# A change to a kernel

A Trainium2 kernel in raw Bass. Each change is traced through the code before it is run; then its result is given, and at the end why.

## The inputs

From the reference program:

~~~python
D_MODEL = 1024
BATCH = 1
SEQ = 128
DEPTH = 2
DEC_BATCH = 1
DEC_SEQ = 512
PAST_LEN = 256
GRID_W = 64
HEAD_DIM = 64
W_A = D_MODEL // 4
W_B = D_MODEL // 2
W_C = D_MODEL - W_A - W_B
H_A = W_A // HEAD_DIM
HD_A = HEAD_DIM
RWKV_DECAY_LORA = 64
RWKV_ICLR_LORA = 64
RWKV_GATE_LORA = 128
DECAY_SCALE = 0.606531
H_B = W_B // HEAD_DIM
DV = HEAD_DIM
DK = HEAD_DIM // 2
ROPE_PAIRS = DK // 4
ROPE_BASE = 10000.0
Q_BLOCK = 128
LRU_BW = HEAD_DIM
LRU_BLOCKS = W_C // LRU_BW
CONV_W = 4
CONV_LEFT = 2
LRU_C = 8.0
PEER_HEADS = 8
PEER_N_KEYS = 128
PEER_TOPK = 16
PEER_DQ = 256
N_EXPERTS = PEER_N_KEYS ** 2
PEER_BLOCK = 128
D_IN = 3 * W_A + 3 * W_B + 2 * W_C
SPLIT_POINTS = (W_A, 2 * W_A, 3 * W_A, 3 * W_A + W_B, 3 * W_A + 2 * W_B, 3 * W_A + 3 * W_B, 3 * W_A + 3 * W_B + W_C)
RMS_EPS = 1e-6
GN_EPS = 64e-5
kernel_name = 'hybrid_diffusion_rwkv7_diffattn_rglru_peer_step'
~~~

The reference program's inputs, by name, type and shape:

~~~text
x_prompt: float32 [1, 128, 1024]
x_sample: float32 [1, 512, 1024]
c: float32 [1, 1024]
cache_k: float32 [1, 2, 8, 256, 64]
cache_v: float32 [1, 2, 8, 256, 64]
state_rwkv: float32 [1, 2, 2, 4, 64, 64]
state_lru: float32 [1, 2, 2, 256]
c_ctx: float32 [1024]
mod_w: float32 [2, 1024, 6144]
mod_b: float32 [2, 6144]
norm1_g: float32 [2, 1024]
norm2_g: float32 [2, 1024]
w_in: float32 [2, 1024, 2816]
w_out: float32 [2, 1024, 1024]
rwkv_w0: float32 [2, 2, 256]
rwkv_wA: float32 [2, 2, 1024, 64]
rwkv_wB: float32 [2, 2, 64, 256]
rwkv_a0: float32 [2, 2, 256]
rwkv_aA: float32 [2, 2, 1024, 64]
rwkv_aB: float32 [2, 2, 64, 256]
rwkv_gA: float32 [2, 1024, 128]
rwkv_gB: float32 [2, 128, 256]
rwkv_kk: float32 [2, 256]
rwkv_ka: float32 [2, 256]
rwkv_rk: float32 [2, 4, 64]
rwkv_ln_g: float32 [2, 256]
diff_lq1: float32 [2, 32]
diff_lk1: float32 [2, 32]
diff_lq2: float32 [2, 32]
diff_lk2: float32 [2, 32]
diff_subln_g: float32 [2, 64]
lru_conv_w: float32 [2, 4, 256]
lru_conv_b: float32 [2, 256]
lru_wa: float32 [2, 2, 4, 64, 64]
lru_ba: float32 [2, 2, 256]
lru_wx: float32 [2, 2, 4, 64, 64]
lru_bx: float32 [2, 2, 256]
lru_lambda: float32 [2, 2, 256]
peer_wq: float32 [2, 1024, 2048]
peer_keys: float32 [2, 8, 2, 128, 128]
peer_u: float32 [2, 16384, 1024]
peer_v: float32 [2, 16384, 1024]
final_norm_g: float32 [1024]
~~~

## The kernel

This version passes the check below. Parts that the changes do not touch are left out, as marked.

~~~python
import itertools
from contextlib import ExitStack
import numpy as np
import concourse.bass as bass
from concourse import mybir
F32 = mybir.dt.float32
U32 = mybir.dt.uint32
F32R = mybir.dt.float32r
BF16 = mybir.dt.bfloat16
F16 = mybir.dt.float16
ALU = mybir.AluOpType
ACT = mybir.ActivationFunctionType
# ... lines 13 to 16 left out
NS = 512
NPR = 128
NT = NS + NPR
TILES = NT // P
PAST = 256
# ... lines 22 to 27 left out
CB = 4
DK = 32
CC = 2
DECAY_SCALE = 0.606531
CH = 64
PH = 8
# ... lines 34 to 59 left out
class Counter:
# ... lines 61 to 69 left out
    def then(self, inst):
        self.did(inst)
        self.wait()
# ... lines 73 to 85 left out
        runs = [n for n in nums if n - 1 not in nums]
# ... lines 87 to 100 left out
class LayerVectors:
# ... lines 102 to 119 left out
    def exps(self, act):
# ... lines 121 to 123 left out
        nc.scalar.activation(g.nsp2[:, :], self.v("lam"), ACT.Exp, scale=-1.0).then_inc(self.lam_exp, 1)
        act.wait_ge(self.lam_exp, 1)
        nc.scalar.activation(g.nsp[:, :], g.nsp2[:, :], ACT.Ln, bias=1.0).then_inc(self.sp, 1)
    def scalars(self, ve):
# ... lines 128 to 133 left out
        c.then(ve.tensor_tensor(g.lam[:, 3:4], g.lam[:, 2:3], v("sub"), ALU.mult))
        c.then(ve.tensor_scalar(g.omka[:, :], v("ka"), -1.0, 1.0, ALU.mult, ALU.add))
        ve.wait_ge(self.sp, 1)
        c.then(ve.tensor_scalar(g.nsp[:, :], g.nsp[:, :], -LRU_C, None, ALU.mult))
# ... lines 138 to 147 left out
class Modulation:
    def __init__(self, g, st, weights, out, n, ring, name="mod", places=None, banks=(5, 6, 7)):
        self.g, self.weights, self.out, self.n = g, weights, out, n
# ... lines 151 to 157 left out
    def load(self, sync, pieces):
        for i in pieces:
            for n in (2 * i, 2 * i + 1):
# ... lines 161 to 163 left out
                sync.dma_start(self.ring[:, n % self.R, :, :], self.weights(i)[:, kc:kc + MC, :]).then_inc(self.w_in[n % self.R], 16)
# ... lines 165 to 202 left out
def load_ahead(g, sync, arrived, vec, weights):
    sync.dma_start(g.vec[:, :], vec).then_inc(arrived, 16)
    for n in range(W_RING):
        sync.dma_start(g.first_w[:, n, :, :], weights(n)).then_inc(arrived, 16)
def first_mod_stage(g):
    nc, d = g.nc, g.dram
    loaded, silu, padded, grouped = (g.sem(f"cond_{x}") for x in ("loaded", "silu", "padded", "groups_ready"))
    with ExitStack() as st, nc.Block() as block:
# ... lines 211 to 224 left out
        def _(ve):
            ve.memset(g.scond[:, :, :], 0.0).then_inc(padded, 1)
            ve.memset(g.rms_eps, RMS_EPS)
            for i, eps in enumerate((SUB_EPS, GN_EPS)):
# ... lines 229 to 252 left out
def mod_shifts(g, c, products, first, n, norm):
    v, ve = g.v, c.eng
    c.then(ve.tensor_tensor(g.modT[:, first:first + n, :], products,
# ... lines 256 to 258 left out
    i, name, part = norm
    c.then(ve.tensor_scalar(g.gain[:, i, :, :], g.modT[:, part * KC:(part + 1) * KC, :], 1.0, None, ALU.add))
    c.then(ve.tensor_tensor(g.gain[:, i, :, :], g.gain[:, i, :, :], v(name).unsqueeze(2).broadcast_to([P, KC, 2]), ALU.mult))
LOG_EXP = "natural_log_exp_and_others"
class RootAhead:
# ... lines 264 to 272 left out
    def sum(self, pe, kc):
        pe.wait_ge(self.squared, kc + 1)
        for bank, (a, b) in enumerate(((0, NS), (NS, NT))):
            mm = pe.matmul(self.g.ps[:, self.BANK + bank, 0:b - a], self.g.ones, self.squares[:, kc, a:b], start=(kc == 0), stop=(kc == KC - 1))
# ... lines 277 to 282 left out
def norm_programs(g, st, name, out, gain, shift, squares, low=None, kept=None, roots=None, chunks=None, ahead=False):
    nc = g.nc
    sq_ready, sum_ready, r_ready = (g.sem(f"{name}_{x}") for x in ("squared", "summed", "root"))
# ... lines 286 to 294 left out
    def scalar(act, then=lambda kc: None):
        if not ahead:
# ... lines 297 to 299 left out
            nc.scalar.activation(rs[:, 0, :], rs[:, 1, :], ACT.Exp, scale=-0.5).then_inc(r_ready, 1)
        for kc in range(KC):
            act.wait_ge(scaled, kc + 1)
            for c, (a, b) in enumerate(((0, NS), (NS, NT))):
# ... lines 304 to 309 left out
            then(kc)
    def tensor(pe):
        for kc in range(KC):
            pe.wait_ge(sq_ready, kc + 1)
            for bank, (a, b) in enumerate(((0, NS), (NS, NT))):
                mm = pe.matmul(g.ps[:, bank, 0:b - a], g.ones, squares[:, kc, a:b], start=(kc == 0), stop=(kc == KC - 1))
            mm.then_inc(sum_ready, 1)
    def vector(ve, then=lambda kc: None):
        if not ahead:
            ve.wait_ge(r_ready, 1)
# ... lines 320 to 322 left out
        for kc in range(KC):
# ... lines 324 to 326 left out
            then(kc)
# ... lines 328 to 338 left out
class Recurrence:
    GATE_COLUMN = (5, 7, 10, 12)
    SEQS = ((0, NS), (NS, NT))
# ... lines 342 to 366 left out
    def convolve(self, ve, k, c):
        w = lambda j: self.g.v("convw", 2 * j + c, 2 * j + c + 1)
        x, o = self.g.proj[:, X0 + c, :], self.xc[c]
        k.then(ve.tensor_scalar(o, x, w(2), self.g.v("convb", c, c + 1), ALU.mult, ALU.add))
        for j in (0, 1, 3):
            for a, b in self.SEQS:
                to, of = (slice(a + 2 - j, b), slice(a, b - 2 + j)) if j < 2 else (slice(a, b - 1), slice(a + 1, b))
                i = ve.scalar_tensor_tensor(o[:, to], x[:, of], w(j), o[:, to], ALU.mult, ALU.add)
                if j == 3 and a == NS:
# ... lines 376 to 379 left out
    def gates(self, pe, column):
        for u, first in enumerate(self.GATE_COLUMN):
            q = column - first
            if q in (0, 1):
# ... lines 384 to 388 left out
                for bank, (x, y) in enumerate(self.SEQS):
                    mm = pe.matmul(self.g.ps[:, 2 * PROJ_RING + bank, 0:y - x], self.w[:, q, dr, c, :], self.xc[c][:, x:y], start=True, stop=True)
                mm.then_inc(self.gate_mm, 1)
    def on_scalar(self, act, column, taken, vectors):
# ... lines 393 to 399 left out
        for u, first in enumerate(self.GATE_COLUMN):
# ... lines 401 to 406 left out
        for u, first in enumerate(self.GATE_COLUMN):
# ... lines 408 to 423 left out
        before = [x for x in range(4) if self.GATE_COLUMN[x] + 1 <= self.GATE_COLUMN[u] + (2 if root else 1)]
        roots = [x for x in range(4) if self.GATE_COLUMN[x] + 3 <= self.GATE_COLUMN[u] + (3 if root else 1)]
        return 2 * len(before) + len(roots)
    def on_vector(self, ve, k, column, taken):
# ... lines 428 to 431 left out
        for u, first in enumerate(self.GATE_COLUMN):
# ... lines 433 to 435 left out
            if column == first + 4:
                k.wait()
                ve.wait_ge(self.a_steps, self.a_steps_of(u, True))
                k.then(ve.tensor_tensor(gi, ga, gi, ALU.mult))
                for j, (x, y) in enumerate(self.SEQS):
# ... lines 441 to 446 left out
                e = NT - 1 if dr == 0 else NS
                ve.tensor_copy(self.last[:, dr, c:c + 1], h[:, e:e + 1]).then_inc(self.finished, 1)
                if dr:
                    ve.wait_ge(self.gel, c + 1)
                    ve.wait_ge(self.finished, u + 1)
                    k.then(ve.tensor_tensor(h, h, self.h[u - 1], ALU.add))
                    x = self.g.proj[:, G0 + c, :]
                    k.did(ve.tensor_tensor(x, x, h, ALU.mult))
        for u, first in enumerate(self.GATE_COLUMN):
            c, dr = divmod(u, 2)
            ga, gi, a, h = self.ga[u], self.gi[u], self.a[u], self.h[u]
            if column == first + 2:
                ve.wait_ge(self.a_steps, self.a_steps_of(u, False))
                k.then(ve.tensor_tensor(ga, a, a, ALU.mult))
                k.then(ve.scalar_tensor_tensor(h, ga, 1.0, h, ALU.add, ALU.mult))
                ve.tensor_scalar(ga, h, -1.0, None, ALU.mult).then_inc(self.roots_in, 1)
                k.did(ve.tensor_tensor(gi, gi, self.xc[c], ALU.mult))
def proj_stage(g, l, wb, gb):
# ... lines 465 to 471 left out
    with ExitStack() as st, nc.Block() as block:
        tmp = g.sb(st, "ropetmp", [P, 2, 2, NS])
# ... lines 474 to 479 left out
        cs = g.sb(st, "ropecs", [P, 2, NS])
# ... lines 481 to 483 left out
        def value_slots(i):
            pair = sorted((NPROJ + 2 * i + j) % W for j in range(2))
            return pair, slice(pair[0], pair[1] + 1, pair[1] - pair[0])
        def weights(n):
            if n < NPROJ:
                return d["w_proj"][l, n]
            i = (n - NPROJ) // 2
            at = i * VP + value_slots(i)[0].index(n % W) * P
            return d["w_v"][l, :, :, at:at + P]
# ... lines 493 to 499 left out
        def _(pool):
# ... lines 501 to 503 left out
            for c in range(ROPE):
                if c >= 2:
                    pool.wait_ge(added, c - 1)
                pool.tensor_tensor(tmp[:, 0, c % 2, :], g.proj[:, Q0 + c, 0:NS], cs[:, 0, :], ALU.mult).then_inc(cosd, 1)
        @block.sync
        def _(sync):
            lru.load(sync)
            at = CI["cos"][0]
            sync.dma_start(cs[:, :, :], d["consts"][:, at:at + 2 * NS]).then_inc(loaded, 16)
            sync.dma_start(perm[:, :], d["consts"][:, CI["perm"][0]:CI["perm"][0] + P]).then_inc(loaded, 16)
            for n in range(W, NW):
                sync.wait_ge(w_lo, n - W + 1)
                sync.dma_start(raw[:, n % W, :, :], weights(n)).then_inc(w_in[n % W], 16)
# ... lines 517 to 543 left out
        def _(pe):
# ... lines 545 to 566 left out
            def rotate(c):
# ... lines 568 to 572 left out
                pe.matmul(g.ps[:, 2 * R + c % 2, :], perm[:, :], g.proj[:, Q0 + c, 0:NS], start=True, stop=True).then_inc(rot, 1)
# ... lines 574 to 591 left out
        def _(ve):
# ... lines 593 to 596 left out
            def rotated(c):
                scale = DK ** -0.5 if Q0 + c < B0 else 1.0
# ... lines 599 to 602 left out
                ve.scalar_tensor_tensor(g.proj[:, Q0 + c, 0:NS], tmp[:, 0, c % 2, :], scale, tmp[:, 1, c % 2, :],
# ... lines 604 to 619 left out
            ve.tensor_scalar(g.proj[:, Q0:B0, NS:NT], g.proj[:, Q0:B0, NS:NT], DK ** -0.5, None, ALU.mult)
# ... lines 621 to 628 left out
def head_sums(g, pe, src, ready, done, n_chunks=CA, first_bank=0):
    for c in range(n_chunks):
        pe.wait_ge(ready, c + 1)
        for bank, (a, b) in enumerate(((0, NS), (NS, NT))):
            mm = pe.matmul(g.ps[:, first_bank + 2 * c + bank, 0:b - a], g.bones, src(c)[:, a:b], start=True, stop=True)
        mm.then_inc(done, 1)
MODS_FIRST = 5
def rwkv_prepare(g, l, keep, mod, wb, gb):
# ... lines 637 to 642 left out
    with ExitStack() as st, nc.Block() as block:
# ... lines 644 to 646 left out
        e = g.outT[:, 0:CA + CB, :].rearrange("p (i j) n -> p i j n", i=2)
# ... lines 648 to 651 left out
        def _(sync):
# ... lines 653 to 658 left out
            sync.dma_start(d["new_k"][l], g.proj[:, B0:B0 + CB, NS:NT]).then_inc(out_done, 16)
# ... lines 660 to 662 left out
        def _(pe):
            n = 0
            def sums(lhs, rhs):
# ... lines 666 to 670 left out
                for bank, (x, y) in enumerate(((0, NS), (NS, NT))):
# ... lines 672 to 674 left out
            for q in range(2):
                for dr in range(2):
                    rows = slice(dr * HD, (dr + 1) * HD)
# ... lines 678 to 687 left out
        def _(act):
            for c in range(CC):
                nc.scalar.activation(g.outT[:, CA + CB + c, :], g.proj[:, G0 + c, :], ACT.Copy).then_inc(moved, 1)
            act.wait_ge(moved, CC)
            n = 0
            for q, dst, bias in ((0, lw, "w0"), (1, aa, "a0")):
                for i in range(4):
                    act.wait_ge(zs, n + 1)
                    nc.scalar.activation(dst[:, i, :], g.flat[:, 1024 * (n % 2):1024 * (n % 2) + NT], ACT.Sigmoid,
# ... lines 697 to 724 left out
        def _(ve):
            k = Counter(ve, kks)
            for c in range(CA):
                k.then(ve.tensor_scalar(kk[:, c, :], g.proj[:, K0 + c, :], v("kk", c, c + 1), None, ALU.mult))
# ... lines 729 to 741 left out
            def key_scale(i):
                c, kh = i % CA, g.proj[:, KH0 + i, :]
                k.then(ve.tensor_scalar(kh, aa[:, i, :], v("ka", c, c + 1), g.omka[:, c:c + 1], ALU.mult, ALU.add))
# ... lines 745 to 772 left out
            for i in range(4):
# ... lines 774 to 787 left out
                for a, b in ((0, NS // CH), (NS // CH, NT // CH)):
# ... lines 789 to 791 left out
HOPS = ["pairs", "lower", "square1", "square2", "square3", "square4", "square5", "inverse"]
STATE_HOPS = ["rhs0", "sa0", "state0", "rhs1", "sa1", "state1"]
XWITH = ("square2", "square3", "square4")
XSUMS = (*XWITH, "square5")
SLOTS = TILES * len(HOPS) + len(STATE_HOPS)
UNITS = [(2 * c + j, t) for c in range(CB) for t in (TILES - 1, *range(TILES - 1)) for j in range(2)]
PER_CHUNK = 2 * TILES
KH = 3 * P
KEYS = NS + PAST
# ... lines 801 to 810 stand in the diff
    return 0 <= u < len(UNITS)
def both_halves(u):
    return range(key_halves(u)) if is_unit(u) else ()
assert SLOTS >= LAG + len(UNITS) + 3
def hop_of(slot):
    step, at = divmod(slot, len(HOPS))
    return (step, HOPS[at]) if step < TILES else None
def state_hop_of(slot):
    step, at = divmod(slot - len(HOPS), len(HOPS))
    return (step, at // 3, STATE_HOPS[at][:-1]) if step >= 0 and at < len(STATE_HOPS) else None
def turn_of(slot):
    step, at = divmod(slot, len(HOPS))
    return (step, at - len(STATE_HOPS)) if step < TILES and at >= len(STATE_HOPS) else None
def takes_before(slot):
    return sum(hop_of(k) is not None and hop_of(k)[1] != "square5" for k in range(slot))
def state_takes(step, i, name):
    return 6 * step + 3 * i + ("rhs", "sa", "state").index(name)
# ... lines 828 to 831 left out
def mix_stage(g, l, keep, wb, gb):
# ... lines 833 to 838 left out
    key_in, high, low_done, put, stacked = (g.sem(f"stack_{x}") for x in ("cached_keys_loaded", "high", "low", "put_by", "landed"))
    x_back = g.sem("x_loaded_back")
    state_in = g.sem("scan_state_loaded")
    bt_ready, bt_taken, tok_ready, tok_taken = (
        g.sem(x) for x in ("keys_turned", "turned_keys_taken", "token_products", "token_products_taken"))
    s_ready, m_ready, e_done, r_ready, scaled = (
# ... lines 845 to 849 left out
    with ExitStack() as st, nc.Block() as block:
# ... lines 851 to 864 left out
        p = g.sb(st, "p", [P, 2, 2, KEYS])
        pd = g.sb(st, "pd", [P, 2, 2 * KH])
        pt = g.sb(st, "pt", [P, 2, 2 * KH])
        mx = g.sb(st, "mx", [P, 2, 2])
        sm = g.sb(st, "sm", [P, 2, 4])
        q_stack, k_stack = g.q_stack, g.k_stack
        blocks = [slice(f * CH, (f + 1) * CH) for f in range(2)]
        def tile(step, dr):
            return TILES - 1 if step == TILES - 1 else (step if dr == 0 else NS // P - 1 - step)
# ... lines 874 to 881 left out
        def scores_of(u):
            both = g.flat[:, 512 * S:512 * S + 2 * KEYS].rearrange("p (c n) -> p c n", c=2)
# ... lines 884 to 886 left out
        def half_keys(u, k):
            return slice(k * KH, (k + 1) * KH) if key_halves(u) == 2 else slice(0, P)
        def raw_parts(c):
            return g.proj[:, Q0 + c, 0:NS], g.proj[:, B0 + c, 0:NS], g.kctx[:, c % 2, :]
        def high_parts(c):
            q, k = (g.outT[:, CA + 2, 0:NS], g.outT[:, CA + 3, 0:NS]) if c == 0 else raw_parts(c - 1)[0:2]
# ... lines 893 to 902 stand in the diff
                for part, of, done in ((0, high_parts(c), high), (1, raw_parts(c), low_done)):
# ... lines 904 to 919 stand in the diff
            sync.dma_start(low[:, :, :], d["consts"][:, CI["lowF"][0]:CI["lowF"][0] + 3 * CH]).then_inc(loaded, 16)
            for h in range(2):
                rows = slice(h * HD, (h + 1) * HD)
                sync.dma_start(szc[rows, :, :, :], d["state_rwkv"][l, h]).then_inc(state_in, 16)
            sync.wait_ge(zeroed, 1)
            for h in range(2):
                rows = slice(h * HD, (h + 1) * HD)
                sync.dma_start(sz[rows, :, :, h * HD:(h + 1) * HD], d["state_rwkv"][l, h]).then_inc(state_in, 16)
            for c in range(CB):
                put_by(c)
                if c + 1 < CB:
# ... lines 931 to 934 left out
            for c in range(1, CB):
                stack(c)
            sync.wait_ge(s_ready, CB * PER_CHUNK)
            sync.dma_start(g.xT[:, :, :], d["x_by"]).then_inc(x_back, 16)
            sync.wait_ge(new_state, updates_before(TILES, 0))
            for h in range(2):
                rows = slice(h * HD, (h + 1) * HD)
                sync.dma_start(d["new_rwkv"][l, h], szc[rows, :, :, :]).then_inc(stored, 16)
        @block.tensor
        def _(pe):
# ... lines 945 to 950 left out
            def key_pairs(dr, h, step, bank, at):
                rows, t = slice(h * HD, (h + 1) * HD), tile(step, dr)
# ... lines 953 to 957 left out
            def turn_keys(dr, t):
                for i, src in enumerate((bh, kh)):
                    for c in range(CA):
                        mm = pe.transpose(g.ps[:, A, (2 * i + c) * P:(2 * i + c + 1) * P], src(dr, c, t), g.ident)
                mm.then_inc(bt_ready, 1)
            units = [(dr, c, h, slice(h * HD, (h + 1) * HD)) for dr in range(2) for c in range(CA) for h in range(2)]
            def hop(name, step, added):
                ts = [tile(step, dr) for dr in range(2)]
                if name == "pairs":
                    if step:
                        pe.wait_ge(tok_taken, step)
                        pe.wait_ge(bt_taken, 2 * step)
                    for dr in range(2):
                        for c in range(CA):
                            for f in blocks:
                                for h in range(2):
                                    rows, at = slice(h * HD, (h + 1) * HD), (2 * dr + c) * 2 * CH
# ... lines 975 to 977 left out
                elif name == "lower":
                    for dr in range(2):
                        for c in range(CA):
                            for f in blocks:
                                for h in range(2):
                                    rows, at = slice(h * HD, (h + 1) * HD), (2 * dr + c) * CH
# ... lines 984 to 987 left out
                else:
# ... lines 989 to 1013 left out
                    if name == "inverse":
                        for dr, c, h, rows in units:
                            col = c * P + h * HD
                            for i, f in enumerate(blocks):
# ... lines 1018 to 1020 left out
            def state_hop(step, i, name, dr):
# ... lines 1022 to 1045 left out
                else:
                    pe.wait_ge(bt_taken, 2 * step + 2)
                    to = [slice((2 * dr + c) * CH, (2 * dr + c + 1) * CH) for c in range(CA)]
                    up = [slice(OUT + x.start, OUT + x.stop) for x in to]
                    for c in range(CA):
                        pe.matmul(g.ps[:, D, to[c]], sz[:, dr, c, :], ar[:, dr, c, ts[dr], 1, hs[dr]],
                                  start=(dr == c == 0), stop=False, skip_group_check=True)
                    for c in range(CA):
                        for j in range(2):
                            for h in range(2):
                                rows, at = slice(h * HD, (h + 1) * HD), c * P + h * HD
                                lhs, m = ((rs[hs[dr], at:at + HD], mb), (g.vtok[hs[dr], ts[dr], at:at + HD], mk))[j]
                                mm = pe.matmul(g.ps[rows, D, to[c]], lhs, m[hs[dr], dr, c, h, a1, :],
                                               start=False, stop=(j == 1), skip_group_check=True)
                    for c in range(CA if state_kept(step, i) else 0):
                        for j in range(2):
                            for h in range(2):
                                rows, at = slice(h * HD, (h + 1) * HD), c * P + h * HD
# ... lines 1064 to 1067 left out
            def scores(u):
                h, t = UNITS[u]
                rows = [slice((h % 2) * HD + c * DK, (h % 2) * HD + (c + 1) * DK) for c in range(2)]
                q = [g.proj[r, Q0 + h // 2, t * P:(t + 1) * P] for r in rows]
                keys = lambda r, a, b: g.proj[r, B0 + h // 2, a:b]
                if u:
                    pe.wait_ge(e_done, 2 * u - 1)
                if t == TILES - 1:
                    for c, r in enumerate(rows):
                        if u and c:
                            pe.wait_ge(e_done, 2 * u)
# ... lines 1079 to 1085 stand in the diff
                        at, i = 512 * S + c * KEYS, 2 * (h % 2) + c
                        mm = pe.matmul(g.flat[:, at + x:at + y], q_stack[:, i, t * P:(t + 1) * P], k_stack[:, i, x:y], start=True, stop=True)
                mm.then_inc(s_ready, 1)
            def turn(u, k):
                pe.wait_ge(comb, u + 1)
                if half_count(u, k) >= 2:
# ... lines 1092 to 1099 left out
            def values(u):
                _, t = UNITS[u]
                pe.wait_ge(pt_ready, half_count(u, key_halves(u) - 1))
                n = 1 if t == TILES - 1 else (NS + PAST) // P
                for k in range(n):
                    for v in (u - 1, u):
                        h = UNITS[v][0]
                        col = slice(256 + h * HD, 256 + (h + 1) * HD)
                        if t == TILES - 1:
                            vk = g.vtok[:, t, col]
                        elif k < NS // P:
                            vk = g.vtok[:, k, col]
                        else:
                            vk = g.vctx[:, k - NS // P, h * HD:(h + 1) * HD]
                        base = (h % 2) * HD
                        mm = pe.matmul(g.ps[base:base + HD, W, KH:KH + P], vk, pt[:, v % 2, k * P:(k + 1) * P],
# ... lines 1116 to 1118 left out
            for slot in range(SLOTS):
                u = slot - LAG
                if is_unit(u - 3) and u % 2 == 0:
                    values(u - 3)
                if hop_of(slot):
                    step, name = hop_of(slot)
                    if slot:
                        pe.wait_ge(byv, takes_before(slot))
                    if na:
                        pe.wait_ge(bya, na)
# ... lines 1129 to 1134 stand in the diff
                    state_hop(*state_hop_of(slot), 0)
                if is_unit(u):
                    scores(u)
                if 1 in both_halves(u - 2):
# ... lines 1139 to 1148 stand in the diff
            def exps(u, c):
                act.wait_ge(m_ready, u + 1)
                if u >= 2:
                    act.wait_ge(comb, u - 1)
# ... lines 1153 to 1159 stand in the diff
                act.wait_ge(t_ready, half_count(u, k))
                if u >= 2:
                    act.wait_ge(o_ready, u // 2)
                nc.scalar.activation(pt[:, u % 2, keys], g.ps[:, W, 0:keys.stop - keys.start], ACT.Copy).then_inc(pt_ready, 1)
            def take_keys(step, dr):
                act.wait_ge(bt_ready, 2 * step + dr + 1)
                if step:
                    act.wait_ge(q_ready, 6 * step)
                nc.scalar.activation(bt[:, dr, :, :].rearrange("p i n -> p (i n)"), g.ps[:, A, :], ACT.Copy).then_inc(bt_taken, 1)
# ... lines 1169 to 1181 left out
            def spread(step, i):
                act.wait_ge(new_state, updates_before(step, i) + 1)
                for h in range(2):
                    rows = slice(h * HD, (h + 1) * HD)
# ... lines 1186 to 1188 left out
                    act.wait_ge(put, 16 * 6 * c)
                    act.wait_ge(key_in, 16 * c)
                for raw, hi in zip(raw_parts(c), high_parts(c)):
                    nc.scalar.activation(hi.bitcast(F32R), raw, ACT.Copy).then_inc(high, 1)
            for slot in range(SLOTS):
                if slot in SPLITS:
# ... lines 1195 to 1206 stand in the diff
                        exps(u, c)
                if state_hop_of(slot):
                    step, i, name = state_hop_of(slot)
                    if name == "state" and state_kept(step, i) and (step, i) != (TILES - 1, 1):
                        spread(step, i)
        @block.vector
        def _(ve):
# ... lines 1214 to 1251 left out
            def take_state(step, i, name):
# ... lines 1253 to 1258 left out
                else:
                    if state_kept(step, i):
# ... lines 1261 to 1263 left out
                        o.then(ve.tensor_tensor(szt[:, :, :, :].rearrange("p d c n -> p (d c n)"), szc[:, :, :, :].rearrange("p d c n -> p (d c n)"),
# ... lines 1265 to 1272 left out
                        at = tile(step, dr) * P + half(i, dr) * CH
                        out = g.outT[:, 0:CA, at:at + CH]
                        last = ve.tensor_tensor(out, out, g.ps[:, D, dr * P:(dr + 1) * P].rearrange("p (c n) -> p c n", c=CA), ALU.add)
                        if dr == 0:
                            o.did(last)
                last.then_inc(q_taken, 1)
# ... lines 1279 to 1288 stand in the diff
                    ve.wait_ge(t_ready, half_count(u - 2, key_halves(u - 2) - 1))
                n = flat_probs(u, 0)
                ve.scalar_tensor_tensor(pd[:, u % 2, 0:n.shape[-1]], n, sm[:, u % 2, 2:3], flat_probs(u, 1),
                                        ALU.mult, ALU.add).then_inc(comb, 1)
            def out(u):
                h, t = UNITS[u]
                ve.wait_ge(o_ready, u // 2 + 1)
                ve.tensor_copy(g.outT[:, CA + h // 2, t * P:(t + 1) * P], g.ps[:, W, KH:KH + P]).then_inc(o_taken, 1)
            ve.memset(sz[:, :, :, :], 0.0).then_inc(zeroed, 1)
            o.then(ve.memset(g.outT[:, 0:CA, :], 0.0))
            ve.wait_ge(loaded, 48)
            nx = 0
            for slot in range(SLOTS):
                u = slot - LAG
                if is_unit(u - 3) and u % 2 == 0:
                    out(u - 3)
                if hop_of(slot):
                    step, name = hop_of(slot)
# ... lines 1307 to 1314 stand in the diff
                    take_state(*state_hop_of(slot))
                if is_unit(u - 1):
                    combine(u - 1)
    return stored, x_back
TAIL_RING = 4
TAIL_RAW = 3
TAIL_SUMS = 3
CHUNKS = [CA + CB, CA + CB + 1, *range(CA, CA + CB), *range(CA)]
def tail_stage(g, l, gt, states_stored, x_back):
# ... lines 1324 to 1332 left out
    SQ, REC, BONUS = CA, CA + CB, CA + CB + CA
    with ExitStack() as st, nc.Block() as block:
# ... lines 1335 to 1338 left out
        s = g.proj[:, Q0:Q0 + CB + CA, :]
        bo = g.proj[:, Q0 + CB + CA:Q0 + CB + 2 * CA, :]
        spare = g.proj[:, Q0 + CB + 2 * CA:NPROJ + 1, :].rearrange("p c n -> p (c n)")
# ... lines 1342 to 1363 left out
        def _(pe):
            def sum_heads(n, src):
                for bank, (a, b) in enumerate(((0, NS), (NS, NT))):
                    mm = pe.matmul(g.ps[:, pair(n) + bank, 0:b - a], g.bones, src[:, a:b], start=True, stop=True)
# ... lines 1368 to 1370 left out
            for c in range(CB):
# ... lines 1372 to 1377 left out
            for c in range(CA):
                pe.wait_ge(rec_sq, c + 1)
                pe.wait_ge(logs, CB - CA + c + 1)
                sum_heads(REC + c, s[:, CB + c, :])
            for c in range(CA):
                pe.wait_ge(bonus, c + 1)
                pe.wait_ge(logs, CB + c + 1)
# ... lines 1385 to 1417 left out
        def _(act):
# ... lines 1419 to 1425 left out
            def log(c):
                act.wait_ge(sums, SQ + c + 1)
                i = int(c >= CB)
                nc.scalar.activation(s[:, c, :], flat(SQ + c), ACT.Ln, scale=1.0 / HD, bias=g.eps[:, i:i + 1]).then_inc(logs, 1)
            def root(c):
                act.wait_ge(logs, c + 1)
                nc.scalar.activation(s[:, c, :], s[:, c, :], ACT.Exp, scale=-0.5).then_inc(roots if c < CB else rec_roots, 1)
            nc.scalar.preload_act_table_set("natural_log_exp_and_others")
            for c in range(CB):
                nc.scalar.activation(s[:, c, :], g.outT[:, CA + c, :], ACT.Square).then_inc(sq, 1)
            for c in range(CA):
                act.wait_ge(centred, c + 1)
                nc.scalar.activation(s[:, CB + c, :], g.outT[:, c, :], ACT.Square).then_inc(rec_sq, 1)
# ... lines 1439 to 1444 left out
            for c in range(CA, CB):
# ... lines 1446 to 1448 left out
            for c in range(CB, CB + CA):
                log(c)
            for c in range(CB, CB + CA):
                root(c)
            for c in range(CA, CB):
# ... lines 1454 to 1456 left out
            for c in range(CB):
# ... lines 1458 to 1469 left out
        def _(ve):
# ... lines 1471 to 1478 left out
            def attention(c):
                ve.wait_ge(roots, c + 1)
                x = g.outT[:, CA + c, :]
                ve.scalar_tensor_tensor(x, x, g.lam[:, 3:4], s[:, c, :], ALU.mult, ALU.mult).then_inc(scaled, 1)
# ... lines 1483 to 1498 left out
            for c in range(CA):
                ve.wait_ge(rec_roots, c + 1)
                x = g.outT[:, c, :]
                k.did(ve.scalar_tensor_tensor(x, x, v("lng", c, c + 1), s[:, CB + c, :], ALU.mult, ALU.mult))
# ... lines 1503 to 1505 left out
            for c in range(CA, CB):
# ... lines 1507 to 1511 left out
            for c in range(CA, CB):
# ... lines 1513 to 1516 left out
            for c in range(CA):
                out_low(CC + CB + c)
# ... lines 1519 to 1529 left out
def residual_take(g, part):
    def take(ve, oc, sums):
        for a, b in ((0, H2), (H2, NS), (NS, NT)):
            c, h = int(a >= NS), a // H2
            x = g.xT[:, bass.ds(oc, 1), a:b]
            i = ve.scalar_tensor_tensor(x, sums[:, h:h + 1, a - h * H2:b - h * H2], g.modT[:, bass.ds(part * KC + oc, 1), c], x,
# ... lines 1536 to 1552 left out
    def load(self, sync, n, slot, first=False):
# ... lines 1554 to 1568 left out
    def gelu_to_spill(self, act, n, slot, times, first=False):
# ... lines 1570 to 1575 left out
class Gathered:
# ... lines 1577 to 1582 left out
    def row_numbers(self, ve, k, x, first, second, base):
        k.then(ve.scalar_tensor_tensor(self.act[x][:, :], first, float(NKEY), second, ALU.mult, ALU.add))
        k.then(ve.tensor_scalar(self.rows[x][:, :], self.act[x][:, :], base, None, ALU.add))
    def gather(self, pool, table, x, slot, to):
        rows = bass.IndirectOffsetOnAxis(self.rows[x][:, slot:slot + 1], 0)
        return pool.indirect_dma_start(to, None, table, rows)
# ... lines 1589 to 1619 left out
def select_stage(g, l, h, v16, i16, sel, hid, own):
# ... lines 1621 to 1635 left out
    def tokens_of(i):
        return slice(tiles_of(i).start * P, tiles_of(i).stop * P)
    def width(i):
        return len(tiles_of(i)) * P
    with ExitStack() as st, nc.Block() as block:
# ... lines 1641 to 1644 left out
        q = g.sb(st, "q", [P, 2, NS])
# ... lines 1646 to 1659 left out
        sm = g.sb(st, "sm", [P, 2, PH])
# ... lines 1661 to 1773 left out
        def _(ve):
            k = Counter(ve, steps)
            best_at, second_at = {}, {}
            def best(i):
                ve.wait_ge(sc_taken, i + 1)
                for x, t in enumerate(tiles_of(i)):
                    k.did(ve.max(v16[:, t, i % NC, 0:8], s[:, i % S_RING, x, :]))
                best_at[i] = k.n
            def second(i):
                k.upto(best_at[i])
                for x, t in enumerate(tiles_of(i)):
                    k.did(ve.match_replace(s2[:, i % 2, x, :], v16[:, t, i % NC, 0:8], s[:, i % S_RING, x, :], NEG))
                replaced = k.n
                for x, t in enumerate(tiles_of(i)):
# ... lines 1788 to 1793 left out
                for x, t in enumerate(tiles_of(i)):
                    k.did(ve.max(v16[:, t, i % NC, 8:16], s2[:, i % 2, x, :]))
                second_at[i] = k.n
            def last(i):
                k.upto(second_at[i])
                for x, t in enumerate(tiles_of(i)):
# ... lines 1800 to 1809 left out
            def top16(values, scratch, best, index, dots):
# ... lines 1811 to 1814 left out
                for i in range(PH):
                    k.did(ve.match_replace(scratch[:, i, :], best[:, i, 0:8], values[:, i, :], NEG))
                    k.did(ve.max_index(index[:, i, 0:8], best[:, i, 0:8], values[:, i, :]))
# ... lines 1818 to 1823 left out
                for i in range(PH):
                    k.did(ve.max_index(index[:, i, 8:16], best[:, i, 8:16], scratch[:, i, :]))
                    dots(i // 4 % 2 * (i % 2))
                k.wait()
            def select(t, dots):
                at = ORDER[t]
                both = v16[:, at, :, :].rearrange("p (h c) k -> p h c k", c=2)
                for out, a, b in ((slice(0, 7 * TOPK), slice(0, 7), slice(0, TOPK)),
                                  (slice(7 * TOPK, TAIL), slice(7, 8), slice(0, P - TAIL)),
                                  (slice(TAIL, P), slice(8, TOPK), slice(0, 1))):
# ... lines 1834 to 1883 left out
                k.did(ve.tensor_reduce(sm[:, 0, :], res[:, 2, :, :], AX.X, ALU.add))
                dots(PH)
                k.wait()
                k.then(ve.reciprocal(sm[:, 1, :], sm[:, 0, :]))
                each = sm[:, 1, :].unsqueeze(2).broadcast_to([P, PH, TOPK])
                if t < SPARSE:
# ... lines 1890 to 1892 left out
                    k.then(ve.tensor_tensor(own.share[t][:, :].rearrange("p (h k) -> p h k", h=PH), res[:, 2, :, :], each, ALU.mult))
# ... lines 1894 to 2001 left out
            def tile(t, q, i, last):
                dims = [P, OCT // DUO, NKEY, DUO]
                keys = iota[:, :, :].unsqueeze(1).broadcast_to(dims)
                def col(j, o):
                    duos = s16[:, j, bass.ds(t * GT_N + o * OCT, OCT)].rearrange("p (d n) -> p d n", n=DUO)
                    return duos.unsqueeze(2).broadcast_to(dims)
                for o in range(NO):
                    ve.wait_ge(mm_ready, t * NO + (o + 1))
                    ve.tensor_tensor(ea[:, o % 2, :, :, :], keys, col(0, o), ALU.is_equal).then_inc(a_eq, 1)
                    ve.tensor_tensor(ob[:, o % 2, :, :, :], keys, col(1, o), ALU.is_equal).then_inc(b_ready, 1)
                    ve.wait_ge(a_eq, t * NO + (o + 1))
                    for part in range(PARTS - 1):
                        ve.tensor_tensor(oa[:, o % 2, part, :, :, :], ea[:, o % 2, :, :, :], col(2 + part, o), ALU.mult)
                    n = (OCT - BY_SCALAR) // DUO
                    done = ve.tensor_tensor(oa[:, o % 2, PARTS - 1, 0:n, :, :], ea[:, o % 2, 0:n, :, :], col(1 + PARTS, o)[:, 0:n], ALU.mult)
                    done.then_inc(a_ready, 1)
# ... lines 2018 to 2020 left out
            def tile(t, q, i, last):
                n, slot = t + (N0 + 1), (q + 1) % U_RING
                for o in range(NO):
                    pe.wait_ge(a_ready, t * NO + (o + 1))
                    pe.wait_ge(a_act, t * NO + (o + 1))
                    pe.wait_ge(b_ready, t * NO + (o + 1))
                    pe.wait_ge(taken, t * NO + (o + 1))
                    for m in range(OCT):
                        at = (4 + m // 4, (m % 4) * P)
                        d, e = divmod(m, DUO)
                        for part in reversed(range(PARTS)):
                            mm = pe.matmul(g.ps[:, at[0], at[1]:at[1] + P], oa[:, o % 2, part, d, :, e], ob[:, o % 2, d, :, e],
                                           start=(part == PARTS - 1), stop=(part == 0))
                    mm.then_inc(mm_ready, 1)
                    if not (last and q == U_RING - 1):
                        if o == 0:
                            pe.wait_ge(hid.u_in[slot], (i + (N0 // U_RING + 1 + (q + 1) // U_RING)) * 16)
                            pe.wait_ge(hid.h_taken, n - 1)
                        half = hid.products(pe, slot, slot % 2, range(o * KC // NO, (o + 1) * KC // NO))
                        if o == NO - 1:
                            half.then_inc(hid.h_ready, 1)
# ... lines 2042 to 2056 left out
            def tile(t, q, i, last):
                b, pairs = q % 2, i * (U_RING // 2) + q // 2
                hid.gelu_to_spill(act, t + N0, b, pairs + N0 // 2)
                act.wait_ge(store[b], pairs * 16 + 16)
                for o in range(NO):
                    if o + 1 < NO:
                        weighted(t, o + 1)
                    elif not (last and q == U_RING - 1):
                        weighted(t + 1, 0)
                    act.wait_ge(mm_ready, t * NO + (o + 3))
                    sums = g.flat[:, OCT * P:2 * OCT * P].rearrange("p (n b) -> p b n", n=OCT)
                    nc.scalar.activation(gw[:, bass.ds(t, 1), :, o * OCT:(o + 1) * OCT], sums[:, 0:GB, :].unsqueeze(1), ACT.Copy,
                                         scale=1.0 / SHARE_SCALE)
                    nc.scalar.activation(stage[:, b, GB:, o * OCT:(o + 1) * OCT], sums[:, GB:, :], ACT.Copy,
                                         scale=1.0 / SHARE_SCALE).then_inc(taken, 1)
# ... lines 2072 to 2075 left out
            def tile(t, q, i, last):
                if not (last and q >= 2):
                    hid.load(sync, t + (N0 + U_RING), q)
                hid.spill(sync, t + N0, q % 2)
                if last and q == U_RING - 1:
                    sync.wait_ge(hid.h_ready, AHEAD - 1)
                    for b in range(2):
                        sync.wait_ge(hid.spilled[b], 16)
                        head.load_spilled(sync, 0, b)
                sync.wait_ge(taken, t * NO + (NO + 1))
                sync.dma_start(d["gates"][:, 1:, bass.ds(t, 1), :],
                               stage[:, q % 2, GB:, :].rearrange("p (g b) n -> p g (b n)", b=GB).unsqueeze(2)).then_inc(store[q % 2], 16)
# ... lines 2088 to 2393 left out
def build(nc, dram):
    ctx = ExitStack()
    with ctx:
# ... lines 2397 to 2401 left out
        g.k_stack = nc.alloc_sbuf_tensor_at("k_stack", [P, 4, KEYS], F32R, offset=at)
        g.q_stack = nc.alloc_sbuf_tensor_at("q_stack", [P, 4, NS], F32R, offset=at + 4 * KEYS * 4)
# ... lines 2404 to 2407 left out
        g.ident, g.ones, g.bones, g.iota = (g.keep[:, i * P:(i + 1) * P] for i in range(4))
# ... lines 2409 to 2412 left out
        lam = g.sb(ctx, "lam", [P, 8])
        g.lam, g.eps, g.rms_eps = lam[:, 0:4], lam[:, 4:6], lam[:, 6:7]
# ... lines 2415 to 2500 left out
def kernel(**inputs):
# ... lines 2502 to 2558 left out
    dram = {k: nc.dram_tensor(k, a.shape, F32, kind="ExternalInput").ap() for k, a in arrays.items()}
# ... lines 2560 to 2563 left out
    for k, s in outs.items():
        dram[k] = nc.dram_tensor(k, s, F32, kind="ExternalOutput").ap()
    dram["gates"] = nc.dram_tensor("gates", (P, NG, TG, GB * GT_N), F32, kind="Internal").ap()
    dram["stacks"] = nc.dram_tensor("stacks", (CB, 2, P, 2 * NS + PAST), F32, kind="Internal").ap()
    dram["x_by"] = nc.dram_tensor("x_by", (P, KC, NT), F32, kind="Internal").ap()
    dram["hidden"] = nc.dram_tensor("hidden", (P, AHEAD, ND), F32, kind="Internal").ap()
# ... lines 2570 to 2579 left out
~~~

## The check

Each version is built for the chip and then run in the instruction-level simulator with its race detector on. The run must end, and the outputs must be finite and agree with the reference within bounds. A version can fail by a data race, a semaphore race, a deadlock, NaN or inf, wrong values, a read of memory that it has not written, or a refusal by the build. The simulator fills memory that was never written with NaN and refuses most reads of bytes that still belong to an earlier tile.

## Change 1, to the kernel above

~~~diff
--- before.py
+++ after.py
@@ -801,10 +801,12 @@
 LAG = 1
 SPLITS = (0, 4, 7, 10)
 Q_PARTS, K_PARTS = (0, 1, 0, 1), (0, 0, 1, 1)
-STACK_DMAS = len(Q_PARTS) * 3
+FIRST_STACK, NEXT_STACK = len(Q_PARTS) * 3, len(Q_PARTS) * 4
 STACK_AT = ((0, NS), (NS, 2 * NS), (2 * NS, 2 * NS + PAST))
 def key_halves(u):
     return 2 if UNITS[u][1] < TILES - 1 else 1
+def stack_loads(c):
+    return FIRST_STACK + NEXT_STACK * c
 def half_count(u, half):
     return sum(key_halves(i) for i in range(u)) + half + 1
 def is_unit(u):
@@ -893,10 +895,19 @@
             return q, k, g.kctx[:, (c + 1) % 2, :]
         @block.gpsimd
         def _(pool):
-            for c in range(CB):
+            def lows(c):
                 for n, (raw, hi) in enumerate(zip(raw_parts(c), high_parts(c))):
                     pool.wait_ge(high, 3 * c + n + 1)
                     pool.tensor_tensor(raw.bitcast(F32R), raw, hi, ALU.subtract).then_inc(low_done, 1)
+            def weights(u):
+                pool.wait_ge(e_done, 2 * u + 2)
+                pool.tensor_tensor(sm[:, u % 2, 2:3], g.ones[:, 0:1], sm[:, u % 2, 0:1], ALU.divide).then_inc(r_ready, 1)
+                pool.tensor_tensor(sm[:, u % 2, 3:4], g.lam[:, 1:2], sm[:, u % 2, 1:2], ALU.divide).then_inc(r_ready, 1)
+            for slot in range(SLOTS):
+                if slot in SPLITS:
+                    lows(SPLITS.index(slot))
+                if is_unit(slot - LAG):
+                    weights(slot - LAG)
         @block.sync
         def _(sync):
             def put_by(c):
@@ -904,16 +915,24 @@
                     for n, (x, y) in enumerate(STACK_AT):
                         sync.wait_ge(done, 3 * c + n + 1)
                         sync.dma_start(d["stacks"][c, part, :, x:y], of[n]).then_inc(put, 16)
+            def fill_stack(c, dst, n, part_of, a, b):
+                x = STACK_AT[n][0]
+                for i, part in enumerate(part_of):
+                    src = d["stacks"][c, part, :, x + a:x + b].rearrange("(u r) n -> r u n", r=DK)
+                    sync.dma_start(dst[i * DK:(i + 1) * DK, :, :].bitcast(F32), src).then_inc(stacked, 16)
             def stack(c):
                 sync.wait_ge(put, 16 * 6 * (c + 1))
                 if c:
+                    sync.wait_ge(s_ready, c * PER_CHUNK - 2)
+                    fill_stack(c, q_stack[:, :, 0:KH], 0, Q_PARTS, 0, KH)
                     sync.wait_ge(s_ready, c * PER_CHUNK)
-                for n, (x, y) in enumerate(STACK_AT):
-                    for b, part in enumerate(Q_PARTS if n == 0 else K_PARTS):
-                        to = slice(b * DK, (b + 1) * DK)
-                        dst = (q_stack[to, :, :], k_stack[to, :, 0:NS], k_stack[to, :, NS:KEYS])[n]
-                        src = d["stacks"][c, part, :, x:y].rearrange("(u r) n -> r u n", r=DK)
-                        sync.dma_start(dst.bitcast(F32), src).then_inc(stacked, 16)
+                    fill_stack(c, k_stack[:, :, 0:NS], 1, K_PARTS, 0, NS)
+                    fill_stack(c, k_stack[:, :, NS:KEYS], 2, K_PARTS, 0, PAST)
+                    fill_stack(c, q_stack[:, :, KH:NS], 0, Q_PARTS, KH, NS)
+                else:
+                    fill_stack(c, q_stack, 0, Q_PARTS, 0, NS)
+                    fill_stack(c, k_stack[:, :, 0:NS], 1, K_PARTS, 0, NS)
+                    fill_stack(c, k_stack[:, :, NS:KEYS], 2, K_PARTS, 0, PAST)
             masks = d["consts"][:, CI["maskF"][0]:CI["maskF"][0] + 4 * CH].rearrange("p (d n) -> p d n", d=2)
             sync.dma_start(mask[:, :, CH:3 * CH], masks).then_inc(loaded, 16)
             sync.dma_start(mask[:, :, 0:CH], masks[:, :, CH:2 * CH]).then_inc(loaded, 16)
@@ -1079,7 +1098,7 @@
                         at = 512 * S + c * KEYS
                         mm = pe.matmul(g.flat[:, at:at + P], q[c], keys(r, NS, NT), start=True, stop=True)
                 else:
-                    pe.wait_ge(stacked, 16 * STACK_DMAS * (h // 2 + 1))
+                    pe.wait_ge(stacked, 16 * stack_loads(h // 2))
                     for c, x, y in ((0, 0, 512), (0, 512, KEYS), (1, 0, 256), (1, 256, KEYS)):
                         if x == 512:
                             pe.wait_ge(e_done, 2 * u)
@@ -1129,6 +1148,10 @@
                     hop(name, step, nx)
                     nx += name in XSUMS
                     na += name.startswith("square")
+                if turn_of(slot) and turn_of(slot)[1] == 1:
+                    step, dr = turn_of(slot)
+                    pe.wait_ge(bt_taken, 2 * step + 1)
+                    turn_keys(dr, tile(step, dr))
                 if is_unit(u - 2):
                     turn(u - 2, 0)
                 if state_hop_of(slot) and state_hop_of(slot)[2] == "state":
@@ -1139,10 +1162,8 @@
                     turn(u - 2, 1)
                 if state_hop_of(slot):
                     state_hop(*state_hop_of(slot), 1)
-                if turn_of(slot):
+                if turn_of(slot) and turn_of(slot)[1] == 0:
                     step, dr = turn_of(slot)
-                    if dr:
-                        pe.wait_ge(bt_taken, 2 * step + 1)
                     turn_keys(dr, tile(step, dr))
         @block.scalar
         def _(act):
@@ -1153,7 +1174,7 @@
                 nc.scalar.activation(flat_probs(u, c), scores_of(u)[:, c, :], ACT.Exp,
                                      bias=mx[:, u % 2, c:c + 1], accum_out=sm[:, u % 2, c:c + 1]).then_inc(e_done, 1)
             def scale_second(u):
-                act.wait_ge(r_ready, u + 1)
+                act.wait_ge(r_ready, 2 * u + 2)
                 nc.scalar.activation(flat_probs(u, 1), flat_probs(u, 1), ACT.Copy, scale=sm[:, u % 2, 3:4]).then_inc(scaled, 1)
             def take_turned(u, k):
                 keys = half_keys(u, k)
@@ -1195,12 +1216,14 @@
                     split_high(SPLITS.index(slot))
                 if hop_of(slot):
                     take(slot, *hop_of(slot))
+                if turn_of(slot) and turn_of(slot)[1] == 1:
+                    take_keys(*turn_of(slot))
                 u = slot - LAG
                 for k in both_halves(u - 2):
                     take_turned(u - 2, k)
                 if is_unit(u - 1):
                     scale_second(u - 1)
-                if turn_of(slot):
+                if turn_of(slot) and turn_of(slot)[1] == 0:
                     take_keys(*turn_of(slot))
                 if is_unit(u):
                     for c in range(2):
@@ -1279,10 +1302,6 @@
             def row_max(u):
                 ve.wait_ge(s_ready, u + 1)
                 ve.tensor_reduce(mx[:, u % 2, :], scores_of(u), AX.X, ALU.max, negate=True).then_inc(m_ready, 1)
-            def weights(u):
-                ve.wait_ge(e_done, 2 * u + 2)
-                o.then(ve.reciprocal(sm[:, u % 2, 2:4], sm[:, u % 2, 0:2]))
-                ve.tensor_scalar(sm[:, u % 2, 3:4], sm[:, u % 2, 3:4], g.lam[:, 1:2], None, ALU.mult).then_inc(r_ready, 1)
             def combine(u):
                 ve.wait_ge(scaled, u + 1)
                 if u >= 2:
@@ -1307,8 +1326,6 @@
                     ve.wait_ge(ready, slot + 1)
                     nx += name in XSUMS
                     take(step, name, nx)
-                if is_unit(u - 1):
-                    weights(u - 1)
                 if is_unit(u):
                     row_max(u)
                 if state_hop_of(slot):
~~~

### Trace

1. The diff, hunk by hunk.
 - Constants: `STACK_DMAS` becomes `FIRST_STACK` = 12, `NEXT_STACK` = 16 and `stack_loads(c)`.
 - gpsimd: the subtractions become `lows(c)`, issued at slots 0, 4, 7 and 10. A new `weights(u)` makes two divides into `sm[:, u % 2, 2:4]`, each adding 1 to `r_ready`.
 - sync: `stack(c)` for c > 0 refills `q_stack[:, :, 0:KH]` two units earlier, then the keys, then `KH:NS`.
 - tensor `scores`: the `stacked` wait becomes `16 * stack_loads(h // 2)`.
 - tensor slots: `turn_keys` for dr 1 moves ahead of the turns and scores. dr 0 stays last.
 - scalar: `scale_second` waits `r_ready` 2u + 2, and `take_keys` for dr 1 moves to just after `take`.
 - vector: `weights` and its call go.

2. Counts of `stacked`. Chunk 0 issues 4 + 4 + 4 = 12 loads. Later chunks issue 4 + 4 + 4 + 4 = 16. The waits are 192, 448, 704 and 960, which equal the cumulative totals. When first met, each needs every DMA issued so far, so no partial arrival can stand in.

3. Does the early refill touch queries still in use? `PER_CHUNK` = 10 and tiles run 4, 0, 1, 2, 3, two units each. For c = 1 the wait is `s_ready` 8, so units 0 to 7 are scored. Units 8 and 9 have t = 3 and read `q_stack[:, i, 384:512]`. `KH` = 384, so the refill writes 0:384, which is disjoint. The keys and 384:512 follow `s_ready` 10. For c = 3 the waits are 28 and 30, with units 28 and 29 again at t = 3. The TensorEngine finishes matmuls in program order, as the Trainium skill states, so the increment on a unit's last matmul covers the earlier ones.

4. Can units 8 and 9 wait on `stacked` 192 while the next chunk increments it? Yes, but unit 2 passed the same wait before `s_ready` could reach 3. All twelve chunk-0 loads are therefore already ordered before PE, and the overlapping increments decide nothing.

5. Source slices. `fill_stack` reads from `STACK_AT[n][0]` plus a to b: 0:384 and 384:512 for queries, 512:1024 and 1024:1280 for keys. The shapes are 32 × 4 × width on both sides, and the part order keeps `Q_PARTS` and `K_PARTS`.

6. Operands of the new divides. `sm`, `g.lam` and `g.ones` are SBUF and [P, 1], so GpSimd touches no PSUM. The values are 1/sm0 and lam/sm1, equal to the old reciprocal and product if `g.ones` holds 1.0. Its constant is left out, but it serves as an unweighted summing matrix, as `g.bones` does beside an explicit `scale=1.0 / HD`. Whether the builder takes a divide there is not printed; the Trainium skill does not say. `g.lam` was made in an earlier stage; that ordering is in left-out lines.

7. Order of pool's reads and writes of `sm`. `pool.wait_ge(e_done, 2 * u + 2)` covers both accumulator outputs of unit u. `scale_second(u)` needs 2u + 2, hence both divides: u = 0 needs 2, u = 20 needs 42, u = 39 needs 80. Could a divide of u + 1 fill the count? Those need `exps(u + 1)`, which scalar issues after `scale_second(u)` in the same slot, so they cannot. `combine(u)` reads column 2 after `scaled` u + 1, which follows `r_ready`. Reuse at u + 2: `exps(u + 2)` waits `comb` u + 1, which is after `combine(u)`, after `scale_second(u)` and after both divides. The rewriting divides wait for that exp.

8. Waits lost with vector's `weights`: `e_done` 2u before `row_max(u)`, and one `o.then`. Does `row_max(u)` overwrite `mx[:, u % 2, :]` while `exps(u - 2)` reads it? `combine(u - 2)`, one slot earlier, waited for `scaled` u - 1, which scalar raised after those exps had fed `r_ready`. In addition `s_ready` u + 1 follows PE's `e_done` 2u waits, taken before the last score matmuls on both the t = 4 and other paths. The old knowledge comes back by this route before `take_state`.

9. Did the removed `o.then` close vector's dr 0 update of `outT`? That update ends in `o.did(last)`. A half is touched again by the other direction at another hop, and between the two lie `take_state` calls whose printed part has an `o.then` when state is kept. In step 4 the state hops fall in slots 42 and 45, while the old weights ended at slot 41, so the tightest reuse never had that wait. The rest of `take_state` is left out; nothing printed depends on the removed count.

10. Does interleaving `lows` with `weights` lock up? Pool at slot 4 has passed `weights(2)`, needing `e_done` 6. Scalar runs `exps(2)` in slot 3, before its own `split_high(1)` in slot 4. Unit 2 needs chunk 0's stack, hence `lows(0)`, which is pool's first work. Scalar itself cannot reach `split_high(1)` without unit 2, so `stack(0)` already had to precede the waits of `put_by(1)`. At slot 7 pool has done `weights(5)`, and `lows(2)` needs `high` 9 from scalar slot 7, whose `put` 192 needs only `lows(1)`. At slot 10, `put` 288 needs `lows(2)`. `weights(6)`, behind `lows(2)`, is first needed at scalar slot 8. No cycle forms.

11. The moved transposes. dr 0 falls in slots 6, 14, …, 38 and dr 1 in 7, 15, …, 39. In slot 7, PE issues the `inverse` hop, waits `bt_taken` 1 and writes bank A. Scalar raised that 1 in slot 6 after `take_turned`, whose turns PE issued in slot 6, and after `scale_second(4)`, fed by exps of slot 5. Scalar slot 7 then runs `take` and `take_keys(0, 1)`, needing `bt_ready` 2, which PE now posts before its later waits. `take_turned` comes next on scalar and the turns come next on PE, so both queues agree. At step 4 the same holds in slots 38 and 39.

12. Bank A and `bt`. `state_hop_of` is None in slots 8s + 7, since at = 7 is beyond the six state hops. PE's next `pairs` waits `bt_taken` 2 * step, covering both takes of A. `bt[:, 1]` is overwritten only after `q_ready` 6 * step, whose hops end at slot 8 * step + 5. The `inverse` hop stays ahead of the transpose as before, and none of the waits formerly between them covered vector's slot-7 take.

13. Weighing: no fault follows from the printed lines. The riskiest access is pool's cross-engine use of `sm`, closed by `act.wait_ge(r_ready, 2 * u + 2)` and the `comb` wait in `exps`. Remaining doubt lies in the legality of the pool divide and the hidden `take_state` lines. The forecast is a pass.

Verdict before the run: it passes the check (chance of passing: 83 in 100).

### Result

The version was refused by the build.

~~~text
AssertionError: tensor_tensor on nc.gpsimd: divide with in0 dt.float32, in1 dt.float32 and out dt.float32 has no Pool-engine datapath: with a floating-point out the Pool engine runs only pow, or add, subtract and mult on floating-point inputs (neuron-cc: NCC_IBIR766 "the Pool engine only supports pow/add/subtract/mult for float TensorTensor", or NCC_IXCG966 / NCC_IXCG083 when in0 is a 32- or 64-bit integer); use nc.vector.tensor_tensor
  line 2461, in build: states_stored, x_back = mix_stage(g, l, keep, wb, gb)
  line 896, in mix_stage: @block.gpsimd
  line 910, in _: weights(slot - LAG)
  line 904, in weights: pool.tensor_tensor(sm[:, u % 2, 2:3], g.ones[:, 0:1], sm[:, u % 2, 0:1], ALU.divide).then_inc(r_ready, 1)
~~~

## Trying a fix

The build refuses the first `pool.tensor_tensor` of the new `weights(u)`: it divides `g.ones[:, 0:1]` by `sm[:, u % 2, 0:1]`, all float32. For a `tensor_tensor` with a floating-point out the Pool engine has only pow, or add, subtract and mult on floating-point inputs. The next line divides `g.lam[:, 1:2]` by column 1 and would be refused too. Step 6 left this as a doubt. A repair needs 1/sm0 and lam/sm1 from the allowed operations. Returning them to vector would undo the move, so both reciprocals become powers with exponent -1 and a mult brings in lambda. The exponent can live in column 7 of `lam`, which no printed line names, set beside `g.rms_eps`. The mult reads what a pow wrote, so it needs a wait, and `r_ready` grows by three per unit.

~~~diff
--- before.py
+++ after.py
@@ -226,4 +226,5 @@
             ve.memset(g.scond[:, :, :], 0.0).then_inc(padded, 1)
             ve.memset(g.rms_eps, RMS_EPS)
+            ve.memset(g.minus_one, -1.0)
             for i, eps in enumerate((SUB_EPS, GN_EPS)):
                 ve.memset(g.eps[:, i:i + 1], eps)
@@ -902,6 +903,8 @@
             def weights(u):
                 pool.wait_ge(e_done, 2 * u + 2)
-                pool.tensor_tensor(sm[:, u % 2, 2:3], g.ones[:, 0:1], sm[:, u % 2, 0:1], ALU.divide).then_inc(r_ready, 1)
-                pool.tensor_tensor(sm[:, u % 2, 3:4], g.lam[:, 1:2], sm[:, u % 2, 1:2], ALU.divide).then_inc(r_ready, 1)
+                pool.tensor_tensor(sm[:, u % 2, 2:3], sm[:, u % 2, 0:1], g.minus_one, ALU.pow).then_inc(r_ready, 1)
+                pool.tensor_tensor(sm[:, u % 2, 3:4], sm[:, u % 2, 1:2], g.minus_one, ALU.pow).then_inc(r_ready, 1)
+                pool.wait_ge(r_ready, 3 * u + 2)
+                pool.tensor_tensor(sm[:, u % 2, 3:4], sm[:, u % 2, 3:4], g.lam[:, 1:2], ALU.mult).then_inc(r_ready, 1)
             for slot in range(SLOTS):
                 if slot in SPLITS:
@@ -1175,5 +1178,5 @@
                                      bias=mx[:, u % 2, c:c + 1], accum_out=sm[:, u % 2, c:c + 1]).then_inc(e_done, 1)
             def scale_second(u):
-                act.wait_ge(r_ready, 2 * u + 2)
+                act.wait_ge(r_ready, 3 * u + 3)
                 nc.scalar.activation(flat_probs(u, 1), flat_probs(u, 1), ACT.Copy, scale=sm[:, u % 2, 3:4]).then_inc(scaled, 1)
             def take_turned(u, k):
@@ -2430,4 +2433,5 @@
         lam = g.sb(ctx, "lam", [P, 8])
         g.lam, g.eps, g.rms_eps = lam[:, 0:4], lam[:, 4:6], lam[:, 6:7]
+        g.minus_one = lam[:, 7:8]
         g.omka = g.sb(ctx, "omka", [P, 2])
         g.nsp = g.sb(ctx, "nsp", [P, 4])
~~~

Pool now issues only pow and mult on float32. Its wait for 3u + 2 counts both powers before the mult, and scalar's wait for 3u + 3 covers all three; the next unit's powers need exps issued after that wait. No SBUF is added. The risks are a left-out use of `lam` column 7, the accuracy of the simulated pow, and a fault in the other hunks that the refusal hid. They are modest, so a pass is expected. Chance of passing: 77 in 100.

The patched version passed the check.

The pass bears out the cause: with pow and mult in place of the divides, the build accepts the Pool weights. It also shows that outputs stay within bounds in the simulator. The sentence that Pool issues only pow and mult holds for `weights(u)` alone; `lows` still issues `ALU.subtract`, which the rule allows. The patched version was not run on a chip. The patch cures the fault and keeps the weights on Pool, at the price of a third Pool instruction per unit and a wait within Pool. Taking `lam` column 7 as free was a guess at left-out lines, which the run did not contradict.

## Why change 1 failed

The rule that decides the case comes from the message: on Pool, a float `tensor_tensor` has a datapath for a few operations, and divide is not among them. Before the change these lines were safe because the reciprocal was `ve.reciprocal` on the vector engine, followed there by a `tensor_scalar` multiply, and Pool's part of this stage was a subtraction.

The line was met at slot 1. `lows(0)` runs at slot 0 with `ALU.subtract`, and with `LAG = 1` the first true `is_unit(slot - LAG)` is slot 1, which calls `weights(0)`.

On a chip. The build refuses this version, so no program exists and nothing reaches a chip.

The trace in hindsight. Step 6 stopped short. It checked memory, shape and values, and then left the operation open with "Whether the builder takes a divide there is not printed", after which step 13 forecast a pass. Step 13 did list "the legality of the pool divide" as remaining doubt, but it gave that doubt too little weight. The list of Pool operations is in the message alone, yet the printed code gave a warning: pool's printed `tensor_tensor` calls use only `ALU.mult` and `ALU.subtract`, while reciprocals go through `ve.reciprocal`. A first float divide on Pool was therefore riskier than the ordering of `sm`, which step 13 named.

Step 9 says the old weights "ended at slot 41". `weights(u - 1)` ran for units up to 39, at slot u + 1 = 41 for the old call's u of 40, so that number is right. The counts in steps 2, 3 and 7 also recount correctly for the version as it was traced. The patched version keeps the stack split and the moved `turn_keys` and `take_keys`, so they did not cause the refusal.

To carry over. When a change moves arithmetic to another engine, check the operation together with its dtypes against what that engine supports, besides memory access and ordering. On Pool, a `tensor_tensor` with a floating-point out has only pow, or add, subtract and mult on floating-point inputs, so the build refuses `ALU.divide` there; a reciprocal can be written as a pow with exponent -1.
